# A change to a kernel

A Trainium2 kernel in raw Bass. Each change is traced through the code before it is run; then its result is given, and at the end why.

## The inputs

From the reference program:

~~~python
D_MODEL = 1024
BATCH = 1
SEQ = 512
DEPTH = 2
CHUNK = 64
Q_BLOCK = 128
N_HEADS = 4
HEAD_DIM = 128
BRANCH_W = N_HEADS * HEAD_DIM
RET_DK = HEAD_DIM
RET_DV = HEAD_DIM
GLA_DK = HEAD_DIM // 2
GLA_DV = HEAD_DIM
GLA_LOWRANK = 16
GLA_TAU = 16.0
FOX_D = HEAD_DIM
N_BRANCH = 3
D_FF = 2816
CONV_W = 3
ROPE_BASE = 10000.0
EPS = 1e-6
IN_SPLITS = (
    N_HEADS * RET_DK, N_HEADS * RET_DK, N_HEADS * RET_DV, N_HEADS * RET_DV,
    N_HEADS * GLA_DK, N_HEADS * GLA_DK, N_HEADS * GLA_DV, GLA_LOWRANK, N_HEADS * GLA_DV,
    N_HEADS * FOX_D, N_HEADS * FOX_D, N_HEADS * FOX_D, N_HEADS,
)
IN_W = sum(IN_SPLITS)
F32 = jnp.float32
N_MIXERS = 2
POOL_WINDOWS = (2, 4, 8, 16)
N_POOL_GROUPS = len(POOL_WINDOWS)
POOL_GROUP_DIM = D_MODEL // N_POOL_GROUPS
HEAD_DIM_2 = 64
N_HEADS_2 = D_MODEL // HEAD_DIM_2
D_ATTN = N_HEADS_2 * HEAD_DIM_2
ATTN_PATTERNS = ((128, 1), (512, 4), (2048, 16))
N_ATTN_GROUPS = len(ATTN_PATTERNS)
ROPE_THETA = 10000.0
NEG_INF = -1e30
def setup_inputs(seed=0):
    out = dict(first_inputs(seed))
    for name, value in second_inputs(seed + 1).items():
        if name != "x":
            out[name + "_2"] = value
    return out
def setup_inputs(seed=0):
    import zlib
    import numpy as np
    out = dict(_drawn_inputs(seed))
    spreads = {}
    factors = {'norm1_g': 4.917,
     'norm2_g': 5.738,
     'b_gla_a': 6.53,
     'b_fox_f': 6.911,
     'ret_norm_g': 8.0,
     'gla_norm_g': 8.0,
     'q_norm_g': 8.0,
     'k_norm_g': 8.0,
     'b_mg': 8.0,
     'b_conv': 8.0,
     'norm_mix_2': 8.0,
     'norm_ffn_2': 8.0,
     'pool_scale_2': 8.0,
     'attn_w_qkv_2': 3.392,
     'attn_w_out_2': 3.322}
    for name, (base, spread) in spreads.items():
        noise = np.random.default_rng([zlib.crc32(name.encode()), seed]).standard_normal(out[name].shape)
        drawn = base * np.exp(spread * noise) if base else spread * noise
        out[name] = jnp.asarray(drawn.astype(out[name].dtype))
    for name, factor in factors.items():
        out[name] = (out[name] * factor).astype(out[name].dtype)
    return out
~~~

## The kernel

This version passes the check below. Parts that the changes do not touch are left out, as marked.

~~~python
from contextlib import ExitStack
from itertools import chain
import concourse.bass as bass
import numpy as np
from concourse import mybir
F32 = mybir.dt.float32
F32R = mybir.dt.float32r
ALU = mybir.AluOpType
ACT = mybir.ActivationFunctionType
AXX = mybir.AxisListType.X
S = 512
D = 1024
# ... lines 13 to 104 left out
    def up(self, *keys):
        self.n += self.step
        for key in keys:
            key = key if isinstance(key, tuple) else (key,)
            if self.sure:
                assert self.table[key] == self.n, (self.sem, key)
            else:
                assert key not in self.table, key
            self.table[key] = self.n
        return self.sem, self.step
    def at(self, *key):
        if self.sure:
            return self.sem, self.table[key]
        return self.sem, 1
# ... lines 119 to 123 left out
    def wait_ge(self, *waits):
        for w in waits:
            if w is None:
                continue
            sem, value = w
            if self.met.get(id(sem), 0) < value:
                self.met[id(sem)] = value
                self.e.wait_ge(sem, value)
# ... lines 132 to 136 left out
class Marks:
    def __init__(self, sem):
        self.const = Mark(sem("const_set"))
        self.dense = Mark(sem("dense_product"))
        self.attn = Mark(sem("attention_product"))
# ... lines 142 to 146 left out
        self.aattn = Mark(sem("act_attention"))
        self.anorm = Mark(sem("act_norm"))
        self.vtake = Mark(sem("dve_evicted"))
        self.vattn = Mark(sem("dve_attention"))
# ... lines 151 to 170 left out
        self.I, self.T, self.out, self.m, self.raw, self.t, self.bank = I, T, out, marks, raw, t, bank
# ... lines 172 to 186 left out
        self.e, self.q, self.K, self.m, self.t, self.bank, self.I = e, Waits(e), K, K.m, K.t, K.bank, K.I
# ... lines 188 to 232 left out
    P.half_left = False
    for l in range(DEPTH):
        P.layer_begins(l)
        P.order = BIG4
# ... lines 237 to 239 left out
        P.order = ["b0", "b1"]
        weave(P.ret_attention(l), beside(P.fox_inputs(l), ada, 16))
        P.order = BIG3
# ... lines 243 to 249 left out
        P.order = BIG4
# ... lines 251 to 263 left out
        P.order = BIG3
    P.order = BIG4
# ... lines 266 to 276 left out
    P.order = BIG4
# ... lines 278 to 286 left out
class TensorSteps(Steps):
    def __init__(self, e, K):
        super().__init__(e, K)
        self.free = {b: None for b in K.bank}
# ... lines 291 to 327 left out
        self.free[b] = freed()
# ... lines 329 to 397 left out
    def head_rows(self, parts, ready, keys):
        e, q, ident = self.e, self.q, self.t["ident"]
        q.wait_ge(*ready, *[self.free[b] for b, _, _ in parts])
        for j in range(4):
            for b, r, row in parts:
                c = 32 * r + j
                r = slice(32 * r, 32 * r + 32)
                mm = e.matmul(self.bank[b][:, j * 128:j * 128 + 128], bc(ident[r, c:c + 1], 128), row[r, :], start=True,
                              stop=True)
        mm.then_inc(*self.m.stat.up(*keys))
    def spread(self, cols, b, ready, key, n=4):
        e, q = self.e, self.q
        q.wait_ge(ready, self.free[b])
        for r in range(n):
            mm = e.transpose(self.bank[b][:, r * 128:r * 128 + 128], bc(cols[:, r:r + 1], 128), self.t["ident"][:, :])
        mm.then_inc(*self.m.stat.up(key))
    def sums(self, nid, hf):
# ... lines 415 to 417 left out
        q.wait_ge(m.vnorm.at("ss", nid, 6, part_of(nid, 6, hf)), m.anorm.at("sq", nid, 7, part_of(nid, 7, hf)),
# ... lines 419 to 424 left out
        self.free[b] = m.anorm.at("sd", nid, hf)
# ... lines 426 to 436 left out
    def startup(self):
        e, q, m, t = self.e, self.q, self.m, self.t
        q.wait_ge(m.const.at("eps"))
        for j, n in ((4, 56), (0, 117), (1, 66), (2, 117), (3, 66)):
            b = ("s0", "s1")[j % 2]
            q.wait_ge(self.free[b], *[p.at(0) for p in m.par], m.con.at(0))
            e.transpose(self.bank[b][:, 0:n], t["PST"][0:n, j, :], t["ident"][0:n, 0:n]).then_inc(*m.stat.up(("par", j)))
# ... lines 444 to 449 left out
    def ada_row(self, i, b, gs=range(4)):
        e, q, m, t = self.e, self.q, self.m, self.t
        out = self.bank[b]
        q.wait_ge(m.anorm.at("ca"), self.free[b])
# ... lines 454 to 473 left out
        self.free[b] = m.vnorm.at("mod", 0, i)
    def first_sums(self):
        e, q, m, t = self.e, self.q, self.m, self.t
        st = self.bank["t1"]
        q.wait_ge(m.vnorm.at("ss", 0, 6, "w"), m.anorm.at("sq", 0, 7, "w"), self.free["t1"])
# ... lines 479 to 483 left out
        self.free["t1"] = m.anorm.at("sd", 0, 1)
# ... lines 485 to 533 left out
        self.free[b] = m.vnorm.at("mod", l, q_)
    def turn_x(self, ks):
        e, q, m, t = self.e, self.q, self.m, self.t
        for k in ks:
# ... lines 538 to 540 left out
            for r in range(4):
                mm = e.transpose(self.bank[b][:, r * 128:r * 128 + 128], t["XS"][:, r, k * 128:k * 128 + 128],
                                 t["ident"][:, :])
            mm.then_inc(*m.stat.up(("x", k)))
            self.free[b] = (m.vnorm if k % 2 else m.anorm).at("x", k)
# ... lines 546 to 558 left out
        e, q, m, t, bank, free = self.e, self.q, self.m, self.t, self.bank, self.free
# ... lines 560 to 594 left out
    def fox_inputs(self, l):
        m, t, bank = self.m, self.t, self.bank
# ... lines 597 to 603 left out
        for i in range(8):
            key = ("fq", l, i) if i < 4 else ("fk", l, i - 4)
# ... lines 606 to 622 left out
    def fox_norm(self, l):
        m, t = self.m, self.t
        for h in range(4):
            if h % 2 == 0:
# ... lines 627 to 632 left out
                for i in (h, 4 + h, 1 + h, 5 + h):
                    self.free[HEAD_BANKS[2 * (i % 2) + i // 4]] = m.vattn.at("fn", l, i)
            yield None
    def fox_attention(self, l):
        e, q, m, t, bank, free = self.e, self.q, self.m, self.t, self.bank, self.free
        steps = [(h, i) for h in range(4) for i in range(4)]
        def bias(h):
            q.wait_ge(m.vtake.at("cum", l), m.room.at("fbr", l), m.vnorm.at("bothR"), free["o"])
            e.matmul(bank["o"][:, :], bc(t["bothR"][64:128, h:h + 1], 128), t["FBR"][64:128, :], start=True,
                     stop=True).then_inc(*m.attn.up(("fc", l, h)))
            free["o"] = m.aattn.at("fc", l, h)
        def score(n):
            h, i = steps[n]
# ... lines 646 to 654 stand in the diff
            h, i = steps[n]
            b = f"t{n % 2}"
            q.wait_ge(m.vattn.at("fp", l, n), free[b])
            for j in range(i + 1):
                mm = e.transpose(bank[b][:, j * 128:j * 128 + 128], t["foxP"][:, n % 3, j * 128:j * 128 + 128],
                                 t["ident"][:, :])
            mm.then_inc(*m.attn.up(("ft", l, n)))
            free[b] = m.aattn.at("ft", l, n)
        def value(h):
            q.wait_ge(m.aattn.at("ft", l, 4 * h + 3), *[m.atake.at("fv", l, r) for r in range(4)],
# ... lines 665 to 691 left out
        e, q, m, t, bank, free = self.e, self.q, self.m, self.t, self.bank, self.free
# ... lines 693 to 704 left out
        e, q, m, t, bank, free = self.e, self.q, self.m, self.t, self.bank, self.free
# ... lines 706 to 902 left out
    def attn_inputs(self):
# ... lines 904 to 908 left out
        def turn_values():
            for p in turned:
                b = self.take_bank(("avr", p))
                q.wait_ge(m.atake.at("avt", p), self.free[b])
                for n in range(4):
                    c = slice(n * 128, n * 128 + 128)
                    mm = e.transpose(self.bank[b][:, c], t["aV"][:, c], t["ident"][:, :])
# ... lines 916 to 952 left out
        e, q, m, t, bank, free = self.e, self.q, self.m, self.t, self.bank, self.free
# ... lines 954 to 963 left out
    def attn_turn(self, s):
        e, q, m, t, bank, free = self.e, self.q, self.m, self.t, self.bank, self.free
# ... lines 966 to 968 left out
        for hh in range(2):
            for j in range(nt):
                c = 128 * (hh * nt + j)
                mm = e.transpose(bank[b][:, c:c + 128], t["aP"][:, s % 3, hh, j * 128:j * 128 + 128], t["ident"][:, :])
        mm.then_inc(*m.attn.up(("at", s)))
        free[b] = m.aattn.at("at", s)
    def attn_value(self, s):
        e, q, m, t, bank, free = self.e, self.q, self.m, self.t, self.bank, self.free
# ... lines 977 to 994 left out
    def attn_order(self):
        e, q, m, t, bank, free = self.e, self.q, self.m, self.t, self.bank, self.free
        V = t["aG"]
        q.wait_ge(m.vattn.at("msum", 0), free["t1"])
        for n in range(4):
            for r in range(4):
                mm = e.matmul(bank["t1"][32 * n:32 * n + 32, r:r + 5:4], t["ident"][:, r:128:4], V[:, n:n + 5:4],
# ... lines 1002 to 1005 left out
        m, free = self.m, self.free
# ... lines 1007 to 1011 left out
    def finish(self):
        e, q, m, t, bank, free = self.e, self.q, self.m, self.t, self.bank, self.free
        def turn(r, u):
# ... lines 1015 to 1017 left out
            for k in range(4 * u, 4 * u + 4):
                q.wait_ge(m.vnorm.at("y", 1) if r >= 2 and k == 7 else m.anorm.at("y", k, part_of(8, k, r // 2)))
                mm = e.transpose(bank[b][:, (k % 4) * 128:(k % 4) * 128 + 128], t["X"][:, k, r * 128:r * 128 + 128],
                                 t["ident"][:, :])
            mm.then_inc(*m.stat.up(("turned", i)))
            free[b] = m.anorm.at("row_out", i) if u else m.vnorm.at("row_out", i)
# ... lines 1024 to 1038 left out
class ScalarSteps(Steps):
# ... lines 1040 to 1043 left out
    def split(self, n):
        e, q, m, t, K = self.e, self.q, self.m, self.t, self.K
        while self.split_to <= n and self.split_to <= max(K.chunks, default=-1):
            c = self.split_to
            self.split_to += 1
            if c in K.chunks and K.chunks[c]["split"]:
                w = K.chunks[c]["width"]
                q.wait_ge(*K.loaded(c))
                e.activation(t["hi"][:, c % NSLOT, 0:w], K.raw[:, c % NSLOT, 0:w], ACT.Copy).then_inc(*m.hi.up(c))
# ... lines 1053 to 1100 left out
    def rstd(self, st, n, width, ready, out, key):
        self.q.wait_ge(ready)
        self.e.activation(out, st[:, 0:n], ACT.Sqrt, bias=self.t["eps"][:, 0:1], scale=1.0 / width).then_inc(*key)
    def square(self, nid, d, part, ready):
# ... lines 1105 to 1107 left out
        if d == 0:
            q.wait_ge(m.stat.at("sum", nid - 1, 1) if nid else None)
            e.activation(t["SS"][:, c], t["X"][:, 0, c], ACT.Square).then_inc(*m.anorm.up(("sq", nid, 0, part)))
# ... lines 1111 to 1113 left out
        e.activation(t["SQ"][:, d % 2, c], t["X"][:, d, c], ACT.Square).then_inc(*m.anorm.up(("sq", nid, d, part)))
# ... lines 1115 to 1119 left out
    def weigh(self, nid, d, part):
        t, c = self.t, cols_of(part)
        if nid == 8 and (d, part) != (7, 1):
            self.e.activation(t["X"][:, d, c], t["X"][:, d, c], ACT.Copy,
                              scale=t["PAR"][:, 544 + d:545 + d]).then_inc(*self.m.anorm.up(("y", d, part)))
    def x_norm(self, nid):
        e, q, m, t = self.e, self.q, self.m, self.t
        B = None if nid >= 4 else t["MOD"][:, nid // 2, 24 * (nid % 2):24 * (nid % 2) + 8]
        for hf in range(2):
            b = ("t1", "s1")[hf]
            c = halves_of(hf)
            self.rstd(self.bank[b], 2, D, m.stat.at("sum", nid, hf), t["RS"][:, 2 * hf:2 * hf + 2],
                      m.anorm.up(("sd", nid, hf)))
            yield None
            for k in range(KD):
                q.wait_ge(m.vnorm.at("nt", nid, hf, k))
                if B is None:
                    e.activation(t["HH"][:, k, c], t["NT"][:, k % 4, :], ACT.Copy).then_inc(*m.anorm.up(("hh", nid, hf, k)))
                else:
                    q.wait_ge(m.vnorm.at("mods", nid // 2, nid % 2))
                    e.activation(t["HH"][:, k, c], t["NT"][:, k % 4, :], ACT.Identity,
                                 bias=B[:, k:k + 1]).then_inc(*m.anorm.up(("hh", nid, hf, k)))
                if hf == 0 and k == 3:
                    yield None
            yield None
    def startup(self):
        e, q, m, t = self.e, self.q, self.m, self.t
        q.wait_ge(m.const.at("eps"))
        e.activation(t["RS"][:, 8:9], t["eps"][:, 0:1], ACT.Silu)
# ... lines 1149 to 1156 stand in the diff
            q.wait_ge(m.vnorm.at("nt", 0, 1, k))
            e.activation(t["HH"][:, k, :], t["NT"][:, 2 * (k % 2):2 * (k % 2) + 2, :].rearrange("p h c -> p (h c)"),
                         ACT.Identity, bias=t["MOD"][:, 0, k:k + 1]).then_inc(*m.anorm.up(("hh", 0, 1, k)))
    def prologue(self):
        m, t = self.m, self.t
        self.e.activation(t["RS"][:, 9:10], t["eps"][:, 0:1], ACT.Sqrt)
        self.turn_x(range(8))
        self.split(1)
        self.rstd(self.bank["t1"], 4, D, m.stat.at("sum", 0, 1), t["RS"][:, 0:4], m.anorm.up(("sd", 0, 0), ("sd", 0, 1)))
        self.split(2)
# ... lines 1167 to 1176 left out
    def turn_x(self, ks):
        e, q, m, t = self.e, self.q, self.m, self.t
        for k in ks:
            b = ("s0", "s1", "o", "t0")[k % 4]
            if k % 2 == 0:
                q.wait_ge(m.stat.at("x", k))
                e.activation(t["X"][:, k, :], self.bank[b][:, :], ACT.Copy).then_inc(*m.anorm.up(("x", k)))
            self.square(0, k, "w", (m.vnorm if k % 2 else m.anorm).at("x", k))
# ... lines 1185 to 1188 left out
    def rope(self, key, half, scale, tmp, kept, after=None):
# ... lines 1190 to 1192 left out
        for p in range(0, 128, 2 * half):
            for d, s in ((p, p + half), (p + half, p)):
                a = e.activation(tmp[d:d + half, :], out[s:s + half, :], ACT.Copy, scale=scale)
# ... lines 1196 to 1201 left out
    def ret_values(self, l):
        e, q, m, t = self.e, self.q, self.m, self.t
        def take(r):
# ... lines 1205 to 1208 left out
            e.activation(N, N, ACT.Copy, scale=-1.0 / 128).then_inc(*m.atake.up(("rvm", l, r)))
# ... lines 1210 to 1216 left out
        e, q, m, t, bank = self.e, self.q, self.m, self.t, self.bank
# ... lines 1218 to 1228 left out
    def fox_inputs(self, l):
# ... lines 1230 to 1236 left out
        e.activation(FFT[z, :], FFT[z, :], ACT.Exp, scale=-1.0).then_inc(*m.atake.up(("fexp", l)))
        q.wait_ge(m.atake.at("fexp", l))
        e.activation(FFT[z, :], FFT[z, :], ACT.Ln, bias=t["one"][z, 0:1]).then_inc(*m.atake.up(("fln", l)))
        for i in range(8):
            key = ("fq", l, i) if i < 4 else ("fk", l, i - 4)
# ... lines 1242 to 1247 left out
            if i == 2:
                q.wait_ge(m.vtake.at("scan", l), m.room.at("fbr", l))
                e.activation(t["FBR"][z, :], FFR[z, :], ACT.Copy, scale=-1.0).then_inc(*m.atake.up(("cumh", l)))
        def take(r):
            key = ("fv", l, r)
            q.wait_ge(m.dense.at(*key), m.stat.at("fsum", l, 1))
            e.activation(t["fv"][:, r, :], self.bank[self.K.where.get(key, "b0")][:, :],
                         ACT.Copy).then_inc(*m.atake.up(key))
# ... lines 1256 to 1262 left out
    def fox_attention(self, l):
        e, q, m, t, bank = self.e, self.q, self.m, self.t, self.bank
        P, PT = t["foxP"], t["foxT"]
        CB = [t["foxC0"], t["foxC1"]]
        steps = [(h, i) for h in range(4) for i in range(4)]
        def bias(h):
            q.wait_ge(m.attn.at("fc", l, h), m.vattn.at("fm", l, 4 * (h - 2) + 3) if h >= 2 else None)
            e.activation(CB[h % 2][:, :], bank["o"][:, :], ACT.Copy).then_inc(*m.aattn.up(("fc", l, h)))
# ... lines 1271 to 1275 left out
        def turned(n):
# ... lines 1277 to 1279 left out
            q.wait_ge(m.attn.at("ft", l, n), m.attn.at("fo", l, h - 2) if h >= 2 else None)
            e.activation(dst, bank[f"t{n % 2}"][:, 0:128 * (i + 1)].rearrange("p (j c) -> p j c", c=128),
                         ACT.Copy).then_inc(*m.aattn.up(("ft", l, n)))
        def value(h):
            q.wait_ge(m.attn.at("fo", l, h))
            e.activation(t["EfH"][:, h, :], bank["o"][:, :], ACT.Copy).then_inc(*m.aattn.up(("ef", l, h)))
# ... lines 1286 to 1297 left out
    def gla_inputs(self, l):
        e, q, m, t = self.e, self.q, self.m, self.t
        def keep_k(u):
            key = ("gk", l, u)
            q.wait_ge(m.dense.at(*key))
            e.activation(t["gk"][:, 2 * u:2 * u + 2, :],
                         self.bank[self.K.where.get(key, "b0")][:, :].rearrange("p (t c) -> p t c", t=2),
                         ACT.Copy).then_inc(*m.atake.up(key))
        def keep_v(r):
            key = ("gv", l, r)
            q.wait_ge(m.dense.at(*key))
            e.activation(t["gv"][:, r, :], self.bank[self.K.where.get(key, "b0")][:, :], ACT.Copy).then_inc(*m.atake.up(key))
        yield from self.project_rows(keep_k)
        yield from self.project_wide(keep_v)
        for c in range(2):
# ... lines 1313 to 1315 left out
            e.activation(t["gq"][:, c, :], self.bank[self.K.where.get(key, "b0")][:, :], ACT.Copy,
                         scale=64 ** -0.5).then_inc(*m.atake.up(key))
    def gla_attention(self, l):
        e, q, m, t, bank = self.e, self.q, self.m, self.t, self.bank
# ... lines 1320 to 1324 left out
        for u in range(2):
            q.wait_ge(m.aattn.at("gabs", l, u))
            e.activation(TA[:, u, :], TA[:, u, :], ACT.Exp, scale=-1.0).then_inc(*m.aattn.up(("gexp", l, u)))
# ... lines 1328 to 1332 left out
        for u in range(2):
            q.wait_ge(m.attn.at("gd", l, u))
            e.activation(ED[:, u, :], bank[f"t{u}"][:, :], ACT.Exp, scale=1.0 / 16).then_inc(*m.aattn.up(("gd", l, u)))
        q.wait_ge(m.attn.at("ga", l))
        e.activation(AD[:, 0:16], bank["s0"][:, 0:16], ACT.Exp, scale=1.0 / 16).then_inc(*m.aattn.up(("ga", l)))
# ... lines 1338 to 1353 left out
    def gated(self, l, which):
# ... lines 1355 to 1357 left out
        for h in range(4):
# ... lines 1359 to 1363 left out
            e.activation(EH[:, h, :], G[:, h, :], ACT.Copy).then_inc(*m.atake.up(("gateh", l, which, h)))
    def mixing(self, l, dp, branches):
# ... lines 1366 to 1380 left out
        for d in (2 * dp, 2 * dp + 1) if n == 1 else ():
            q.wait_ge(m.vtake.at("mixed", l, d, 1))
            e.activation(t["MH"][:, d, :], t["MX"][:, d % 2, :], ACT.Copy).then_inc(*m.atake.up(("mh", l, d)))
# ... lines 1384 to 1417 left out
    def ffn_jobs(self, i, j):
        e, q, m, t = self.e, self.q, self.m, self.t
        f, b = j // 2, j // 2 % 2
        CB, PAR = t["CB"], t["PAR"]
        if j % 2:
            q.wait_ge(m.vtake.at("gateup", i, f))
            e.activation(t["FH"][:, f, :], CB[:, b, :], ACT.Copy).then_inc(*m.atake.up(("fh", i, f)))
# ... lines 1425 to 1428 left out
        if i >= 2:
            e.activation(CB[:, b, :], out[:, :], ACT.Silu).then_inc(*m.atake.up(("silu", i, f)))
# ... lines 1431 to 1433 left out
        e.activation(CB[:, b, :], out[:, :], ACT.Identity, scale=PAR[:, w2:w2 + 1],
                     bias=PAR[:, bias:bias + 1]).then_inc(*m.atake.up(("tap", i, f)))
        q.wait_ge(m.vtake.at("conv", i, f))
        e.activation(CB[:, b, :], CB[:, b, :], ACT.Silu).then_inc(*m.atake.up(("silu", i, f)))
    def ffn_up(self, i):
        yield from self.projects(range(2 * KF), (1, 3, 5, 7)[i], lambda j: self.ffn_jobs(i, j))
    def pool_mixer(self):
        e, q, m, t = self.e, self.q, self.m, self.t
        def high(d):
            q.wait_ge(m.vtake.at("mean", d))
            e.activation(t["PH"][:, d, :], self.bank[POOL_BANKS[d % 2]][:, :], ACT.Copy).then_inc(*m.atake.up(("ph", d)))
        def scaled(d):
            q.wait_ge(m.dense.at("z", d))
            e.activation(t["ZH"][:, d, :], self.bank[self.K.where.get(("z", d), "b0")][:, :], ACT.Copy,
                         scale=t["PAR"][:, 552 + d:553 + d]).then_inc(*m.atake.up(("z", d)))
        def take(j):
# ... lines 1450 to 1454 left out
            e.activation(t["U"][:, d % 2, 16:16 + S], self.bank[self.K.where.get(key, "b0")][:, :],
                         ACT.Copy).then_inc(*m.atake.up(key))
# ... lines 1457 to 1476 left out
    def attn_inputs(self):
# ... lines 1478 to 1484 left out
        def keep_rows(u):
            key = ("av", 0, u)
            q.wait_ge(m.dense.at(*key))
            e.activation(t["av"][:, 2 * u:2 * u + 2, 0:256],
                         self.bank[self.K.where.get(key, "b0")][:, :].rearrange("p (t c) -> p t c", t=2),
                         ACT.Copy).then_inc(*m.atake.up(key))
        def keep_tile(p):
            out = self.bank[self.K.where.get(("avt", p), "b0")]
            q.wait_ge(m.dense.at("avt", p), m.attn.at("avr", p - 1) if p > 2 else None)
            if p < 3:
                a = e.activation(t["aV"][:, :], out[:, :], ACT.Copy)
            else:
                a = e.activation(t["aV"][:, :].rearrange("p (r l) -> p r l", r=4),
                                 out[:, :].rearrange("p (l r) -> p r l", r=4), ACT.Copy)
            a.then_inc(*m.atake.up(("avt", p)))
        def turn_values():
            for p in turned:
                q.wait_ge(m.attn.at("avr", p))
                e.activation(t["av"][:, :, p * 128:p * 128 + 128],
                             self.bank[self.K.where.get(("avr", p), "b0")][:, :].rearrange("p (t c) -> p t c", t=4),
                             ACT.Copy).then_inc(*m.atake.up(("av", p, 0)))
# ... lines 1506 to 1541 left out
    def attn_heads(self):
        e, q, m, t, bank = self.e, self.q, self.m, self.t, self.bank
        def exp(s):
# ... lines 1545 to 1547 left out
            for hh in range(2):
                c = 4 * (2 * p + hh) + n
                P = t["aP"][:, s % 3, hh, 0:w]
                a = e.activation(P, P, ACT.Exp, scale=-1.0, bias=t["aM"][:, c:c + 1], accum_out=t["aDEN"][:, c:c + 1])
            a.then_inc(*m.aattn.up(("ae", s)))
        def turned(s):
# ... lines 1554 to 1556 left out
            e.activation(t["aPT"][:, c:c + w], bank[f"t{s % 2}"][:, 0:w], ACT.Copy).then_inc(*m.aattn.up(("at", s)))
        def value(s):
            p, n = PAIRS[s]
            if n == 3:
                q.wait_ge(m.attn.at("ao", s))
                e.activation(t["MO"][:, p, :], bank["o"][:, :],
                             ACT.Copy).then_inc(*m.aattn.up(("mo", p)))
# ... lines 1564 to 1581 left out
    def attn_merge(self):
        e, q, m, t = self.e, self.q, self.m, self.t
        for p in range(8):
            q.wait_ge(m.vattn.at("mo", p))
            e.activation(t["YH"][:, p, :], t["aT"][:, p % 2, :], ACT.Copy).then_inc(*m.aattn.up(("yh", p)))
    def finish(self):
        e, q, m, t, bank = self.e, self.q, self.m, self.t, self.bank
        def store(r):
            i = 2 * r + 1
            q.wait_ge(m.stat.at("turned", i), m.vnorm.at("r", 8, r // 2))
            e.activation(t["OT"][:, r, 512:1024], bank[TURN_BANKS[r][1]][:, :], ACT.Copy,
                         scale=t["RS"][:, r:r + 1]).then_inc(*m.anorm.up(("row_out", i)))
# ... lines 1594 to 1607 left out
class VectorSteps(Steps):
# ... lines 1609 to 1647 left out
    def x_update(self, nid, d, part, gate):
# ... lines 1649 to 1653 left out
        if gate is None:
            a = e.tensor_tensor(X[:, d, c], out[:, c], X[:, d, c], ALU.add)
        else:
            a = e.scalar_tensor_tensor(out=X[:, d, c], in0=out[:, c], scalar=gate[:, d:d + 1], in1=X[:, d, c],
                                       op0=ALU.mult, op1=ALU.add)
        a.then_inc(*m.vnorm.up(("x", nid, d, part)))
        self.add_late(nid, d, part)
    def add_late(self, nid, d, part):
        e, q, m, t = self.e, self.q, self.m, self.t
        if self.late is not None:
            dd, pp, before = self.late
            c = cols_of(pp)
            q.wait_ge(m.anorm.at("sq", nid, dd, pp), before)
            e.tensor_tensor(t["SS"][:, c], t["SS"][:, c], t["SQ"][:, dd % 2, c], ALU.add).then_inc(
# ... lines 1668 to 1670 left out
        if d == 0:
            self.summed = m.anorm.at("sq", nid, 0, part)
        elif d < KD - 1:
            self.late = (d, part, self.summed)
    def x_norm(self, nid):
        e, q, m, t = self.e, self.q, self.m, self.t
        X, HH, HL, NT, PAR = t["X"], t["HH"], t["HL"], t["NT"], t["PAR"]
# ... lines 1678 to 1681 left out
        for hf in range(2):
            RS = t["RS"][:, 2 * hf:2 * hf + 2]
            q.wait_ge(m.anorm.at("sd", nid, hf))
# ... lines 1685 to 1688 left out
            for k in range(KD + 1):
# ... lines 1690 to 1694 left out
                if k:
                    j = k - 1
                    q.wait_ge(m.anorm.at("hh", nid, hf, j))
                    if B is None:
                        a = e.tensor_tensor(HL[:, j, c], NT[:, j % 4, :], HH[:, j, c].bitcast(F32), ALU.subtract)
                    else:
                        a = e.scalar_tensor_tensor(out=HL[:, j, c], in0=NT[:, j % 4, :], scalar=B[:, j:j + 1],
                                                   in1=HH[:, j, c].bitcast(F32), op0=ALU.add, op1=ALU.subtract)
# ... lines 1703 to 1706 left out
    def startup(self):
# ... lines 1708 to 1714 left out
        e.tensor_tensor(t["bothR"][:, :], t["ident"][:, 96:100], t["ident"][:, 64:68], ALU.add).then_inc(
            *m.vnorm.up(("bothR",)))
    def ada_add(self, l, q_):
# ... lines 1718 to 1721 left out
        e.tensor_tensor(t["MOD"][:, l, a:z], self.out_of(("col", l, q_))[:, 0:z - a], t["PAR"][:, c + a:c + z],
                        ALU.add).then_inc(*m.vnorm.up(*[("mod", l, r) for r in rows]))
    def first_mods(self, i):
# ... lines 1725 to 1729 left out
        e.tensor_tensor(pairs(t["MOD"][:, 0, 0:16])[:, :, two], pairs(self.out_of(("col", 0, i))[:, 0:4]),
                        pairs(t["PAR"][:, c:c + 16])[:, :, two], ALU.add).then_inc(*m.vnorm.up(("mod", 0, i)))
        q.wait_ge(m.vnorm.at("mod", 0, i))
        e.scalar_tensor_tensor(out=t["NA"][:, 0, two], in0=t["MOD"][:, 0, 8 + 2 * i:10 + 2 * i], scalar=1.0,
                               in1=t["PAR"][:, g:g + 2], op0=ALU.add, op1=ALU.mult).then_inc(
# ... lines 1735 to 1740 left out
    def prologue(self):
# ... lines 1742 to 1745 left out
        q.wait_ge(m.anorm.at("sd", 0, 1))
        e.reciprocal(t["RS"][:, 0:4], t["RS"][:, 0:4]).then_inc(*m.vnorm.up(("r", 0, 0), ("r", 0, 1)))
        self.first_low(2)
    def first_low(self, n):
# ... lines 1750 to 1752 left out
        e.tensor_tensor(t["lo"][:, n, 0:1024], self.K.raw[:, n, 0:1024], t["hi"][:, n, 0:1024].bitcast(F32),
                        ALU.subtract).then_inc(*m.vnorm.up(("lo", n)))
    def first_tiles(self):
# ... lines 1756 to 1764 left out
        def low(k):
            q.wait_ge(m.anorm.at("hh", 0, 1, k))
            e.scalar_tensor_tensor(out=t["HL"][:, k, :], in0=NT[k % 2], scalar=B[:, k:k + 1],
                                   in1=HH[:, k, :].bitcast(F32), op0=ALU.add, op1=ALU.subtract).then_inc(
# ... lines 1769 to 1776 left out
    def ada(self, l, q_):
        e, q, m, t = self.e, self.q, self.m, self.t
        AA, CA = t["AA"], t["CA"]
        for g in range(4):
# ... lines 1781 to 1784 left out
            for k in range(2):
                kk = 2 * g + k
                done = [("ada", l, q_, kk)] + ([("chunk", n)] if k and g < 3 else [])
                if kk == 0:
                    q.wait_ge(m.anorm.at("ca"), m.stat.at("col", 0, 3) if (l, q_) == (0, 4) else
                              m.vnorm.at("ada", *((l, q_ - 1) if q_ else (l - 1, 11)), "s"))
                    a = e.tensor_scalar(AA[:, :], raw[:, 0:512], CA[:, 0:1], None, ALU.mult)
                else:
                    q.wait_ge(m.vnorm.at("ada", l, q_, kk - 1))
                    a = e.scalar_tensor_tensor(out=AA[:, :], in0=raw[:, k * 512:k * 512 + 512], scalar=CA[:, kk:kk + 1],
                                               in1=AA[:, :], op0=ALU.mult, op1=ALU.add)
# ... lines 1796 to 1810 left out
    def ada_sums(self, l, q_, n, room):
# ... lines 1812 to 1817 left out
        e.tensor_reduce(t["AS"][:, 16 * i:16 * i + 16], room.rearrange("p (b i) -> p b i", i=32), AXX, ALU.add).then_inc(
# ... lines 1819 to 1827 left out
    def mods(self, l, which):
# ... lines 1829 to 1832 left out
        e.scalar_tensor_tensor(out=t["NA"][:, 2 * l + which, :], in0=t["MOD"][:, l, s + 8:s + 16], scalar=1.0,
                               in1=t["PAR"][:, c:c + 8], op0=ALU.add, op1=ALU.mult).then_inc(
# ... lines 1835 to 1837 left out
    def rope(self, key, dst, scale, tmp, cos, sin):
        self.rope_cos(key, dst, scale, cos, self.m.cos.at(key[1]), self.m.atake.at(*key))
        self.rope_sin(key, dst, dst, tmp, tmp, sin, self.m.sin.at(key[1]))
    def rope_cos(self, key, dst, scale, cos, table, more):
        self.q.wait_ge(self.m.dense.at(*key), table, more)
        self.e.scalar_tensor_tensor(out=dst, in0=self.out_of(key)[:, :], scalar=scale, in1=cos, op0=ALU.mult,
                                    op1=ALU.mult).then_inc(*self.m.vtake.up(("cosine", *key)))
    def rope_sin(self, key, dst, src, tmp, swapped, sin, table):
# ... lines 1846 to 1849 left out
        e.tensor_tensor(dst, src, swapped, ALU.add).then_inc(*m.vtake.up(key))
# ... lines 1851 to 1857 left out
    def ret_values(self, l):
        e, q, m, t = self.e, self.q, self.m, self.t
        def take(r):
# ... lines 1861 to 1863 left out
            e.tensor_reduce(N, self.out_of(key)[:, :].rearrange("p (n c) -> p n c", c=128), AXX,
                            ALU.add).then_inc(*m.vtake.up(("rvs", l, r)))
        yield from self.project_wide(take)
    def ret_attention(self, l):
        e, q, m, t, bank = self.e, self.q, self.m, self.t, self.bank
# ... lines 1869 to 1892 left out
    def fox_inputs(self, l):
# ... lines 1894 to 1901 left out
        e.tensor_scalar(FFR[z, :], out[z, :], t["BF"][z, l:l + 1], None, ALU.add).then_inc(*m.vtake.up(("small", l)))
        for i in range(8):
            key = ("fq", l, i) if i < 4 else ("fk", l, i - 4)
# ... lines 1905 to 1909 left out
            if i == 1:
                q.wait_ge(m.atake.at("fln", l), m.vtake.at("small", l))
                e.scalar_tensor_tensor(out=FFT[z, :], in0=FFR[z, :], scalar=0.0, in1=FFT[z, :], op0=ALU.min,
                                       op1=ALU.subtract).then_inc(*m.vtake.up(("logf", l)))
                q.wait_ge(m.vtake.at("logf", l))
                e.tensor_tensor_scan(FFR[z, :], bc(one, S), FFT[z, :], 0.0, ALU.mult, ALU.add).then_inc(
                    *m.vtake.up(("scan", l)))
            if i == 3:
                q.wait_ge(m.atake.at("cumh", l), m.room.at("fbr", l))
                e.scalar_tensor_tensor(out=t["FBR"][64:68, :], in0=FFR[z, :], scalar=-1.0,
                                       in1=t["FBR"][z, :].bitcast(F32), op0=ALU.mult, op1=ALU.subtract).then_inc(
# ... lines 1921 to 1923 left out
    def fox_roots(self, l, k):
        R = self.t["foxR"][:, k, :]
        self.q.wait_ge(self.m.aattn.at("fsd", l, k))
        self.e.reciprocal(R, R).then_inc(*self.m.vattn.up(("fr", l, k)))
    def fox_norm(self, l):
        e, q, m, t, bank = self.e, self.q, self.m, self.t, self.bank
        PAR, GQ = t["PAR"], t["GQ"]
        cq, ck = pcol(l, "q_norm_g"), pcol(l, "k_norm_g")
        e.tensor_scalar(GQ[:, 0:1], PAR[:, cq:cq + 1], 128 ** -0.5, None, ALU.mult).then_inc(*m.vattn.up(("gq", l)))
        for h in range(4):
            for i, dst, col in ((h, t["fq"], GQ[:, 0:1]), (4 + h, t["fk"], PAR[:, ck:ck + 1])):
                b = HEAD_BANKS[2 * (h % 2) + i // 4]
                q.wait_ge(m.stat.at("fspread", l, i), m.vattn.at("gq", l), m.vtake.at(("fq", "fk")[i // 4], l, h))
                e.scalar_tensor_tensor(out=dst[:, h, :], in0=dst[:, h, :], scalar=col, in1=bank[b][:, :], op0=ALU.mult,
                                       op1=ALU.mult).then_inc(*m.vattn.up(("fn", l, i)))
            yield None
    def fox_attention(self, l):
        e, q, m, t, bank = self.e, self.q, self.m, self.t, self.bank
        P, M, R = t["foxP"], t["foxM"], t["foxD"]
        CB = [t["foxC0"], t["foxC1"]]
        steps = [(h, i) for h in range(4) for i in range(4)]
# ... lines 1945 to 1955 stand in the diff
            e.reciprocal(R[:, n:n + 1], R[:, n:n + 1]).then_inc(*m.vattn.up(("frec", l, n)))
            q.wait_ge(m.vattn.at("frec", l, n))
            e.tensor_scalar(P[:, n % 3, 0:w], P[:, n % 3, 0:w], R[:, n:n + 1], None, ALU.mult).then_inc(
                *m.vattn.up(("fp", l, n)))
        def value(h):
# ... lines 1961 to 1971 stand in the diff
    def gla_inputs(self, l):
        yield from self.project_rows(lambda u: None)
        yield from self.project_wide(lambda r: None)
        for c in range(2):
            yield from self.tile()
    def gla_attention(self, l):
        e, q, m, t, bank = self.e, self.q, self.m, self.t, self.bank
        LA, TA, ED, AD, SA, GO = t["LA"], t["TA"], t["ED"], t["AD"], t["SA"], t["GO"]
        yield None
        for u in range(2):
            q.wait_ge(m.aattn.at("gln", l, u))
            e.scalar_tensor_tensor(out=LA[:, u, :], in0=bank[f"s{u}"][:, :], scalar=0.0, in1=TA[:, u, :], op0=ALU.min,
                                   op1=ALU.subtract).then_inc(*m.vattn.up(("la", l, u)))
# ... lines 1985 to 1993 left out
        for p2 in range(2):
            q.wait_ge(m.attn.at("gkv", l, p2), m.aattn.at("ga", l))
            for n in range(8):
                for hh in range(2):
# ... lines 1998 to 2002 left out
                    else:
                        q.wait_ge(m.vattn.at("gs", l, p2, n - 1, hh))
                        a = e.scalar_tensor_tensor(out=SA[r, p2, n, :], in0=SA[r, p2, n - 1, :],
                                                   scalar=AD[r, p2 * 8 + n:p2 * 8 + n + 1], in1=kv, op0=ALU.mult,
                                                   op1=ALU.add)
# ... lines 2008 to 2026 left out
    def gated(self, l, which):
# ... lines 2028 to 2030 left out
        for h in range(4):
# ... lines 2032 to 2035 left out
            e.tensor_tensor(EL[:, h, :], G[:, h, :], EH[:, h, :].bitcast(F32), ALU.subtract).then_inc(
                *m.vtake.up(("gated", l, which, h)))
    def mixing(self, l, dp, branches):
        e, q, m, t = self.e, self.q, self.m, self.t
        SG, MX = t["SG"], t["MX"]
        for n in branches:
# ... lines 2042 to 2044 left out
            for u in range(2):
# ... lines 2046 to 2053 left out
                else:
                    e.tensor_tensor(SG[:, u, :], out[:, :], SG[:, u, :], ALU.mult).then_inc(*m.vtake.up(("br", l, d, n)))
                    q.wait_ge(m.vtake.at("br", l, d, n))
                    e.tensor_tensor(MX[:, u, :], MX[:, u, :], SG[:, u, :], ALU.add).then_inc(
                        *m.vtake.up(("mixed", l, d, n)))
        for d in (2 * dp, 2 * dp + 1) if n == 1 else ():
            q.wait_ge(m.atake.at("mh", l, d))
            e.tensor_tensor(t["ML"][:, d, :], MX[:, d % 2, :], t["MH"][:, d, :].bitcast(F32), ALU.subtract).then_inc(
# ... lines 2062 to 2096 left out
    def ffn_jobs(self, i, j):
        e, q, m, t = self.e, self.q, self.m, self.t
        f, b = j // 2, j // 2 % 2
        CB = t["CB"]
        if j % 2:
            key = ("gateup", i, f)
            q.wait_ge(m.dense.at(*key), m.atake.at("silu", i, f))
            e.tensor_tensor(CB[:, b, :], CB[:, b, :], self.out_of(key)[:, :], ALU.mult).then_inc(*m.vtake.up(key))
            q.wait_ge(m.atake.at("fh", i, f))
            e.tensor_tensor(t["FL"][:, f, :], CB[:, b, :], t["FH"][:, f, :].bitcast(F32), ALU.subtract).then_inc(
                *m.vtake.up(("ff", i, f)))
        elif i < 2:
# ... lines 2109 to 2112 left out
            e.scalar_tensor_tensor(out=CB[:, b, 1:S], in0=out[:, 0:S - 1], scalar=tap(1), in1=CB[:, b, 1:S],
                                   op0=ALU.mult, op1=ALU.add).then_inc(*m.vtake.up(("conv1", i, f)))
            q.wait_ge(m.vtake.at("conv1", i, f))
            e.scalar_tensor_tensor(out=CB[:, b, 2:S], in0=out[:, 0:S - 2], scalar=tap(0), in1=CB[:, b, 2:S],
                                   op0=ALU.mult, op1=ALU.add).then_inc(*m.vtake.up(("conv", i, f)))
    def ffn_up(self, i):
        yield from self.projects(range(2 * KF), (1, 3, 5, 7)[i], lambda j: self.ffn_jobs(i, j))
    def pool_mixer(self):
        e, q, m, t = self.e, self.q, self.m, self.t
        e.memset(t["U"][:, :, 0:16], 0.0).then_inc(*m.vtake.up(("none",)))
        def low(d):
            q.wait_ge(m.atake.at("ph", d))
            e.tensor_tensor(t["PL"][:, d, :], self.bank[POOL_BANKS[d % 2]][:, :], t["PH"][:, d, :].bitcast(F32),
                            ALU.subtract).then_inc(*m.vtake.up(("p", d)))
        def scaled(d):
            q.wait_ge(m.atake.at("z", d))
            e.scalar_tensor_tensor(out=t["ZL"][:, d, :], in0=self.out_of(("z", d))[:, :],
                                   scalar=t["PAR"][:, 552 + d:553 + d], in1=t["ZH"][:, d, :].bitcast(F32),
                                   op0=ALU.mult, op1=ALU.subtract).then_inc(*m.vtake.up(("z", d)))
        def take(j):
# ... lines 2133 to 2138 left out
            q.wait_ge(m.atake.at("pool", d), m.vtake.at("none"),
                      m.vtake.at("p", POOL_IN[j - 2]) if j >= 2 else m.anorm.at("sd", 4, 1))
            e.tensor_tensor_scan(W[:, :], self.out_of(("pool", d))[:, :], U[:, 16 - w:16 - w + S], 0.0, ALU.add,
                                 ALU.subtract).then_inc(*m.vtake.up(("sum", d)))
# ... lines 2143 to 2146 left out
            e.scalar_tensor_tensor(out=W[:, :], in0=W[:, :], scalar=1.0 / w, in1=U[:, 16:16 + S], op0=ALU.mult,
                                   op1=ALU.subtract).then_inc(*m.vtake.up(("mean", d)))
# ... lines 2149 to 2202 left out
    def attn_heads(self):
        e, q, m, t, bank = self.e, self.q, self.m, self.t, self.bank
        M, DEN, R = (t[x] for x in ("aM", "aDEN", "aR"))
# ... lines 2206 to 2208 left out
        def top(s):
# ... lines 2210 to 2212 left out
            for hh in range(2):
                k = 4 * (2 * p + hh) + n
                a = e.tensor_tensor_reduce(t["aP"][:, s % 3, hh, 0:w], bank[f"s{hh}"][:, 0:w],
                                           attn_mask(t, 2 * p + hh, n), 1.0, 3e38, ALU.add, ALU.min, M[:, k:k + 1])
            a.then_inc(*m.vattn.up(("am", s)))
        def scale(s):
# ... lines 2219 to 2223 left out
            for hh in range(2):
                k = 4 * (2 * p + hh) + n
                P = t["aP"][:, s % 3, hh, 0:w]
                a = e.tensor_scalar(P, P, R[:, k:k + 1], None, ALU.mult)
            a.then_inc(*m.vattn.up(("ap", s)))
        for i in range(ATTN_STEPS):
# ... lines 2230 to 2234 left out
            if 1 <= i < 33:
                scale(i - 1)
# ... lines 2237 to 2248 left out
    def lse_top(self, g):
        e, q, m, t = self.e, self.q, self.m, self.t
        V, M, LT = t["aG"], t["aM"], t["aLT"]
# ... lines 2252 to 2254 left out
        e.tensor_reduce(V[:, 8 * g:8 * g + 4], self.lse_view(M, g), AXX, ALU.min).then_inc(*m.vattn.up(("mtop", g)))
        q.wait_ge(m.vattn.at("mtop", g))
        top = V[:, 8 * g:8 * g + 4].unsqueeze(2).to_broadcast([128, 4, h1 - h0])
        e.tensor_tensor(self.lse_view(LT, g), top, self.lse_view(M, g), ALU.subtract).then_inc(*m.vattn.up(("mdiff", g)))
    def lse_sum(self, g):
        e, q, m, t = self.e, self.q, self.m, self.t
        V, DEN, LT = t["aG"], t["aDEN"], t["aLT"]
# ... lines 2262 to 2267 left out
        e.tensor_reduce(V[:, 8 * g + 4:8 * g + 8], self.lse_view(LT, g), AXX, ALU.add).then_inc(*m.vattn.up(("msum", g)))
    def group_views(self):
        W, V = self.t["aL"], self.t["aG"]
# ... lines 2271 to 2273 left out
    def group_tops(self):
# ... lines 2275 to 2279 left out
        e.tensor_tensor(share, W.unsqueeze(1).to_broadcast([128, 3, 4]), tops, ALU.subtract).then_inc(
            *m.vattn.up(("mgap",)))
    def group_shares(self):
# ... lines 2283 to 2287 left out
        e.tensor_reduce(W, share.rearrange("p g n -> p n g"), AXX, ALU.add).then_inc(*m.vattn.up(("mtot",)))
# ... lines 2289 to 2291 left out
        e.tensor_tensor(share, share, W.unsqueeze(1).to_broadcast([128, 3, 4]), ALU.mult).then_inc(
            *m.vattn.up(("mal",)))
    def attn_merge(self):
        e, q, m, t, bank = self.e, self.q, self.m, self.t, self.bank
# ... lines 2296 to 2298 left out
        for p in range(9):
# ... lines 2300 to 2307 left out
            if p:
                q.wait_ge(m.aattn.at("yh", p - 1))
                e.tensor_tensor(t["YL"][:, p - 1, :], F[:, (p - 1) % 2, :], t["YH"][:, p - 1, :].bitcast(F32),
                                ALU.subtract).then_inc(*m.vattn.up(("y", p - 1)))
    def finish(self):
        e, q, m, t, bank = self.e, self.q, self.m, self.t, self.bank
# ... lines 2314 to 2318 left out
        def root(hf):
            RS = t["RS"][:, 2 * hf:2 * hf + 2]
            q.wait_ge(m.anorm.at("sd", 8, hf))
# ... lines 2322 to 2328 left out
        q.wait_ge(m.anorm.at("sq", 8, 7, 1))
# ... lines 2330 to 2336 left out
def pool_program(e, K):
# ... lines 2338 to 2340 left out
    for n, chunk in sorted(K.chunks.items()):
# ... lines 2342 to 2345 left out
        e.tensor_tensor(t["lo"][:, s, 0:w], K.raw[:, s, 0:w], t["hi"][:, s, 0:w].bitcast(F32), ALU.subtract).then_inc(
# ... lines 2347 to 2354 left out
def sync_program(e, K):
# ... lines 2356 to 2358 left out
        before = n - NSLOT
# ... lines 2360 to 2406 left out
    for r in range(4):
        q.wait_ge(m.vnorm.at("row_out", 2 * r), m.anorm.at("row_out", 2 * r + 1))
        e.dma_start(K.out[0, r * 128:r * 128 + 128, :], t["OT"][:, r, :]).then_inc(*m.stored[r].up(0))
    q.wait_ge(*[s.at(0) for s in m.stored])
def places(nc):
    with ExitStack() as ctx:
# ... lines 2413 to 2415 left out
        at = [base]
        t = {}
        def fixed(name, shape, dt=F32):
            n = int(np.prod(shape[1:])) * 4
            t[name] = nc.alloc_sbuf_tensor_at(name, shape, dt, offset=at[0])
            at[0] += (n + 31) // 32 * 32
        fixed("X", [128, 8, S])
        t["OT"] = nc.alloc_sbuf_tensor_at("OT", [128, 4, D], F32, offset=at[0])
        fixed("HH", [128, 8, S], F32R)
        fixed("HL", [128, 8, S], F32R)
        raw = nc.alloc_sbuf_tensor_at("raw", [128, NSLOT, 1024], F32, offset=at[0])
        fixed("lo", [128, NSLOT, 1024], F32R)
        fixed("hi", [128, NSLOT, 1024], F32R)
        fixed("CON", [128, CON_W])
        c = 0
        for name, n in CON:
            t[name] = t["CON"][:, c:c + n]
            c += n
        t["causal"] = t["window"][:, 128:256]
        for name, n in (("PAR", 640), ("ones", 2), ("eps", 2),
                        ("CA", 8), ("RS", 16), ("GQ", 2), ("BF", 2), ("foxM", 16), ("foxD", 16),
# ... lines 2437 to 2444 stand in the diff
        fixed("NA", [128, 4, 8])
        fixed("aG", [128, 24])
        fixed("AA", [128, S])
        fixed("AS", [128, 64])
        big = (at[0] + 127) // 128 * 128
        assert big + 49 * TB <= nc.sbuf_usable_end, big + 49 * TB - nc.sbuf_usable_end
        def area(name, tile, shape, dt=F32):
            t[name] = nc.alloc_sbuf_tensor_at(name, shape, dt, offset=big + int(tile * TB))
            assert big + int(tile * TB) + int(np.prod(shape[1:])) * 4 <= big + 49 * TB, name
        area("SQ", 44, [128, 2, S])
# ... lines 2455 to 2462 left out
        area("fq", 12, [128, 4, S])
        area("fk", 16, [128, 4, S])
# ... lines 2465 to 2473 left out
        area("retS", 28, [128, 4, S])
        area("fqS", 16, [128, 4, S])
        area("fkS", 20, [128, 4, S])
        area("foxR", 32, [128, 2, 128])
        area("retR", 34, [128, 128])
        area("GLR", 46, [128, S])
        area("FBR", 46, [128, S], F32R)
        area("FFR", 47, [128, S])
        area("FFT", 48, [128, S])
        area("foxP", 36, [128, 3, S])
# ... lines 2484 to 2489 stand in the diff
        area("SA", 36, [128, 2, 8, 128])
        area("GO", 20, [128, 4, S])
        area("ErH", 12, [128, 4, S], F32R)
        area("ErL", 16, [128, 4, S], F32R)
        area("EgH", 0, [128, 4, S], F32R)
        area("EgL", 4, [128, 4, S], F32R)
        area("LA", 36, [128, 2, S])
        area("TA", 38, [128, 2, S])
        area("ED", 41, [128, 2, S])
# ... lines 2499 to 2507 left out
        area("CB", 44, [128, 2, S])
# ... lines 2509 to 2526 left out
        bank = {b: ctx.enter_context(nc.psum_tensor(b, [128, S], F32))
                for b in ("b0", "b1", "b2", "s0", "s1", "t0", "t1", "o")}
        return ctx.pop_all(), t, raw, bank
def build(nc, I, T, out):
    stack, t, raw, bank = places(nc)
# ... lines 2532 to 2585 left out
~~~

## The check

Each version is built for the chip and then run in the instruction-level simulator with its race detector on. The run must end, and the outputs must be finite and agree with the reference within bounds. A version can fail by a data race, a semaphore race, a deadlock, NaN or inf, wrong values, a read of memory that it has not written, or a refusal by the build. The simulator fills memory that was never written with NaN and refuses most reads of bytes that still belong to an earlier tile.

## Change 1, to the kernel above

~~~diff
--- before.py
+++ after.py
@@ -646,9 +646,8 @@
             b = f"s{n % 2}"
             w = 128 * (i + 1)
             o = bank[b]
-            q.wait_ge(m.vattn.at("fn", l, h), m.vattn.at("fn", l, 4 + h), free[b], m.anorm.at("causalR"))
-            e.matmul(o[:, 0:w], t["fq"][:, h, i * 128:w], t["fk"][:, h, 0:w], start=True, stop=False)
-            e.matmul(o[:, i * 128:w], t["identR"][:, :], t["causalR"][:, :], start=False,
+            q.wait_ge(m.vattn.at("fn", l, h), m.vattn.at("fn", l, 4 + h), free[b])
+            e.matmul(o[:, 0:w], t["fq"][:, h, i * 128:w], t["fk"][:, h, 0:w], start=True,
                      stop=True).then_inc(*m.attn.up(("fs", l, n)))
             free[b] = m.vattn.at("fm", l, n)
         def turn(n):
@@ -1149,8 +1148,6 @@
         q.wait_ge(m.vnorm.at("par", 4))
         e.activation(t["CA"][:, :], t["PAR"][:, 512 + 48:512 + 56], ACT.Silu).then_inc(*m.anorm.up(("ca",)))
         q.wait_ge(m.con.at(0))
-        e.activation(t["identR"][:, :], t["ident"], ACT.Copy).then_inc(*m.anorm.up(("identR",)))
-        e.activation(t["causalR"][:, :], t["causal"], ACT.Copy, scale=-1.0).then_inc(*m.anorm.up(("causalR",)))
     def high(self, ks):
         e, q, m, t = self.e, self.q, self.m, self.t
         for k in ks:
@@ -1945,11 +1942,25 @@
         def top(n):
             h, i = steps[n]
             w = 128 * (i + 1)
-            q.wait_ge(m.attn.at("fs", l, n), m.aattn.at("fc", l, h), m.attn.at("ft", l, n - 3) if n >= 3 else None)
-            e.tensor_tensor_reduce(P[:, n % 3, 0:w], bank[f"s{n % 2}"][:, 0:w], CB[h % 2][:, 0:w], 1.0, -3e38, ALU.add,
-                                   ALU.max, M[:, n:n + 1]).then_inc(*m.vattn.up(("fm", l, n)))
+            d = w - 128
+            q.wait_ge(m.attn.at("fs", l, n), m.vattn.at("fcm", l, h), m.attn.at("ft", l, n - 3) if n >= 3 else None)
+            if i:
+                e.tensor_tensor_reduce(P[:, n % 3, 0:d], bank[f"s{n % 2}"][:, 0:d], CB[h % 2][:, 0:d], 1.0, -3e38, ALU.add,
+                                       ALU.max, t["foxM2"][:, n:n + 1]).then_inc(*m.vattn.up(("fmo", l, n)))
+            e.tensor_tensor_reduce(P[:, n % 3, d:w], bank[f"s{n % 2}"][:, d:w], t["foxCM"][:, h % 2, d:w], 1.0, -3e38,
+                                   ALU.add, ALU.max, M[:, n:n + 1]).then_inc(*m.vattn.up(("fm", l, n)))
             q.wait_ge(m.vattn.at("fm", l, n))
+            if i:
+                e.tensor_tensor(M[:, n:n + 1], M[:, n:n + 1], t["foxM2"][:, n:n + 1], ALU.max).then_inc(
+                    *m.vattn.up(("fmax", l, n)))
+                q.wait_ge(m.vattn.at("fmax", l, n))
             e.tensor_scalar(M[:, n:n + 1], M[:, n:n + 1], -1.0, None, ALU.mult).then_inc(*m.vattn.up(("fneg", l, n)))
+        def masked(h):
+            q.wait_ge(m.aattn.at("fc", l, h))
+            e.tensor_tensor(t["foxCM"][:, h % 2, :].rearrange("p (b c) -> p b c", b=4),
+                            CB[h % 2][:, :].rearrange("p (b c) -> p b c", b=4),
+                            t["causal"].unsqueeze(1).to_broadcast([128, 4, 128]), ALU.subtract).then_inc(
+                *m.vattn.up(("fcm", l, h)))
         def scale(n):
             w = 128 * (steps[n][1] + 1)
             q.wait_ge(m.aattn.at("fe", l, n))
@@ -1961,11 +1972,14 @@
             q.wait_ge(m.aattn.at("ef", l, h))
             e.tensor_tensor(t["EfL"][:, h, :], bank["o"][:, :], t["EfH"][:, h, :].bitcast(F32), ALU.subtract).then_inc(
                 *m.vattn.up(("ef", l, h)))
+        masked(0)
         for n in range(19):
             if n < 16:
                 top(n)
             if 1 <= n <= 16:
                 scale(n - 1)
+            if n in (1, 7, 11):
+                masked((n + 1) // 4 + (n == 1))
             if n >= 6 and n % 4 == 2:
                 value((n - 6) // 4)
             yield None
@@ -2437,8 +2451,7 @@
                         ("AD", 16), ("RVM", 16), ("aM", 64), ("aLT", 64), ("aDEN", 64), ("aR", 64), ("aL", 16)):
             fixed(name, [128, n])
         fixed("WA", [128, 256])
-        fixed("identR", [128, 128], F32R)
-        fixed("causalR", [128, 128], F32R)
+        fixed("foxM2", [128, 16])
         fixed("bothR", [128, 4], F32R)
         t["one"] = t["ones"]
         fixed("MOD", [128, 2, 48])
@@ -2484,6 +2497,7 @@
         area("foxT", 39, [128, 7 * S])
         area("foxC0", 31, [128, S])
         area("foxC1", 35, [128, S])
+        area("foxCM", 8, [128, 2, S])
         area("gk", 0, [128, 4, 256])
         area("gv", 2, [128, 4, S])
         area("gq", 6, [128, 2, S])
~~~

### Trace

1. Hunks in order.
 - PE `score`: the identity-times-causal matmul and the wait on `causalR` go, and the score matmul becomes a closed group in `s0`/`s1`.
 - ACT `startup`: the `identR` and `causalR` copies go.
 - DVE `top`: the row maximum is split into an off-diagonal part (`foxM2`, mark `fmo`) and a diagonal part (`foxM`, mark `fm`), joined under `fmax`. `masked(h)` fills `foxCM`, mark `fcm`.
 - DVE loop: `masked(0)` runs before it, the others at n = 1, 7, 11.
 - Fixed memory: two 128-wide tiles leave and `foxM2` of 16 columns arrives.
 - Area: `foxCM` takes tiles 8 and 9.

2. The score matmul. Does one matmul still define every byte read? It writes `o[:, 0:w]` with `start=True, stop=True`. For i = 3 that is 512 fp32 columns, one full bank. The Trainium skill's PSUM page says the first matmul overwrites its outputs, so nothing depends on the removed second one. `free[b]` is `fm`, issued after `fmo`. Bank `s0` is therefore released only after both reads, since vattn counts increments of an in-order engine and `fm`'s value includes `fmo`'s.

3. The removed wait. It ordered only reads of `causalR` and `identR`, both gone from this matmul. The `fn` waits still cover `fq` and `fk`. The removed ACT copies also removed two `anorm` increments. `up` and `at` take numbers from a table by key, so no printed line fixes an old count. No other printed line names either tile.

4. Does the arithmetic keep the mask? Before, the diagonal block held score - causal, and CB was added. Now `foxCM` = CB - causal in each of four blocks, and the diagonal reduce uses columns d:w. For i = 2, w = 384 and d = 256, so block 2 of `foxCM` has the same 128-column causal pattern. The off-diagonal columns 0:256 use plain CB. The sign agrees with the old `scale=-1.0`. The sum is grouped differently, but unmasked entries have causal zero under the old meaning. A large masking value wins in both forms.

5. Row maximum. For i = 0, only the diagonal reduce runs and `fneg` follows after `fm`. For i = 3, `fmo` writes M2 column n, `fm` writes M column n, the wait on `fm` covers both, and the max is followed by its own `fmax` wait before the negate. The Vector page warns that a same-engine read after write needs a semaphore. Each such link has one. For n = 15 the last column is 15 of 16. M2 is never read for i = 0, where it is unwritten.

6. `foxCM` producer and consumer. `top` waits `fcm` of h before reading. `masked(h)` waits `fc`, so CB is complete. The loop formula gives n = 1: 0 + 1 = 1; n = 7: 2; n = 11: 3. Each precedes tops 4, 8 and 12. Does a refill overwrite a slot in use? `masked(2)` writes slot 0 after top(7), while slot 0's last reader is top(3), whose `fm` was waited on. `masked(3)` writes slot 1 after top(11); its last reader, top(7), is complete.

7. CB reuse. ACT `bias(2)` waits `fm` of step 3 before replacing CB 0. `masked(0)`, and the `fmo` reads of steps 1 to 3, all lie earlier in the vattn count. For h = 3 the wait is `fm` 7, after `masked(1)` at n = 1. The old wait therefore still covers the added readers.

8. Can the earlier demand for `fc` block? `masked(1)` comes after top(1) and scale(0), before top(2). PE bias(1) needs `free["o"]`, which is ACT's `fc` 0. `masked(2)` at n = 7 follows value(0) at n = 6, so the `ef` increment that could free `o` has been issued. `masked(3)` at n = 11 follows value(1) at n = 10. Before, the first needs were at tops 4, 8 and 12, one to three iterations later. The PE and ACT loops that place bias(1), bias(2) and bias(3) are left out; a cycle would need bias(1) to sit behind turn(1), or bias(2) behind turn(7). No printed line says so, and the dependencies that do show close.

9. Operand legality. Each `tensor_tensor_reduce` has one PSUM input and one SBUF input, as the Trainium skill's PSUM page permits. `masked` has two SBUF inputs, both starting at partition 0, hence the same quadrant. The views match: [128, 4, 128] for output, CB and the broadcast. `causal` is written by the constant load. DVE's `startup` reads `ident` from the same CON region, and the PE's later dependencies follow that load too.

10. Tiles 8 and 9. With 2 KiB per tile, `foxCM` [128, 2, 512] covers exactly two. Printed neighbours in this phase include `gk` 0-1, `gv` 2-5, `gq` 6-7, `fq` 12-15, `fk` 16-19, `foxC0` 31, `foxC1` 35, `foxP` 36-38, `foxT` 39-45: no overlap. The GLA inputs, which may run beside this phase, end at tile 7. `fv`, the retention values and the kept retention output have left-out offsets. An old PE reader there would be ordered before `masked(0)` through `fc` 0, because the Trainium skill's TensorE page states that matmuls complete in program order. A tensor kept live across the phase at tile 8 would be damaged, but no printed line places one there.

11. Space. Fixed memory loses 1024 bytes per partition and gains 64. The area stays within 49 tiles. This closes by the sign of the change.

12. Weighing. The mask algebra, slot rotation, maximum chain and bank release all close. The riskiest new access is `masked(h)` writing `foxCM` at tile 8. Within fox attention it is closed by `q.wait_ge(m.vattn.at("fm", l, n))` for older readers, and by the `fcm` wait for new ones. The remaining doubt is the hidden tenancy of tiles 8-9 and the hidden PE bias placement. A pass is forecast.

Verdict before the run: it passes the check (chance of passing: 72 in 100).

### Result

The version passed the check.

## Why change 1 passed

A near version deadlocked:

~~~text
DeadlockException: Deadlock detected!
simulate(): machine quiescent with 41 timeline(s) still parked — deadlock:
  core 0 I-17127: parked on SemWait { wait: SyncWait { sync_type: semaphore, id: 111, ant_name: Some("dve_attention"), wait_mode: sem_ge_imm, wait_value: Some(84), wait_reg: None }, receive_overhead_ns: 7 }
  core 0 I-20671: parked on SemWait { wait: SyncWait { sync_type: semaphore, id: 111, ant_name: Some("dve_attention"), wait_mode: sem_ge_imm, wait_value: Some(83), wait_reg: None }, receive_overhead_ns: 8 }
[cut]
~~~

From that version to this one:

~~~diff
--- before.py
+++ after.py
@@ -1977,8 +1977,8 @@
             if n < 16:
                 top(n)
-            if n in (1, 8, 12):
-                masked((n + 3) // 4 if n > 1 else 1)
             if 1 <= n <= 16:
                 scale(n - 1)
+            if n in (1, 7, 11):
+                masked((n + 1) // 4 + (n == 1))
             if n >= 6 and n % 4 == 2:
                 value((n - 6) // 4)
~~~

The order of `masked(h)` and `top(n)` in the DVE queue was the easiest thing to break. `top(n)` waits `m.vattn.at("fcm", l, h)`, which DVE itself increments, so `masked(h)` must be issued before `top(4*h)`.

Here `if n in (1, 7, 11)` with `(n + 1) // 4 + (n == 1)` gives heads 1, 2 and 3, ahead of tops 4, 8 and 12. `masked(0)` precedes the loop.

The near version called `masked(2)` at n = 8 and `masked(3)` at n = 12, after `top(n)`. `steps[8]` is (2, 0), so `top(8)` waits for an increment issued later in the same queue. The rule is in the code: an in-order queue cannot pass a wait that only its own later instruction meets.

Counting from `masked(0)` as 1, `fneg` of step 8 is 47 and `fcm` of head 2 is 48 in the near version. The message's 83 and 84 on `dve_attention` are likely those two, offset by 36. The preceding count is left out and the message is cut, so the pair is not proved.

The near version also placed `masked(1)` before `scale(0)`. Whether that alone blocks depends on left-out PE and ACT lines. `scale` now goes first.

The trace in hindsight. The forecast was right. Step 6 decided it: heads 1, 2, 3 are computed at n = 1, 7, 11 and "Each precedes tops 4, 8 and 12", the property the near version broke. Step 8 is false in one clause: "a cycle would need bias(1) to sit behind turn(1), or bias(2) behind turn(7)". Other placements would also close one: ACT's bias(1) behind exp(2), which waits `fneg` 2, or ACT's bias(2) behind exp(8), which waits `fneg` 8; both come after the respective `masked`. Steps 8 and 10 rested on left-out lines, the PE placement of `bias` and the other tenants of tiles 8 and 9. The pass settles both for the simulator, not for the chip.

To carry over. When a precomputation moves into the queue that consumes it, list the first consumer's loop index and check that the producer is issued before it in that queue, including the order of calls within one iteration.
